# A change to a kernel

A Trainium2 kernel in raw Bass. Each change is traced through the code before it is run; then its result is given, and at the end why.

## The inputs

From the reference program:

~~~python
D_MODEL = 1024
BATCH = 1
SEQ = 128
DEPTH = 2
DEC_BATCH = 1
DEC_SEQ = 512
PAST_LEN = 128
GRID_W = 64
N_MIXERS = 2
N_MLA = (DEPTH + 1) // 2
N_CONV = DEPTH // 2
N_HEADS = 8
Q_LORA = 512
KV_LORA = 256
QK_NOPE = 128
QK_ROPE = 64
QK_DIM = QK_NOPE + QK_ROPE
V_DIM = 128
ROPE_THETA = 10000.0
CONV_WIDTH = 31
CONV_PAD = (CONV_WIDTH - 1) // 2
D_FF = ((8 * D_MODEL // 3 + 255) // 256) * 256
Q_BLOCK = 128
EPS = 1e-6
kernel_name = "hybrid_mla_conformer_diffusion_step"
_drawn_inputs = setup_inputs
def setup_inputs(seed: int = 0) -> dict:
    key = jax.random.key(seed)
    ks = iter(jax.random.split(key, 64))
    f32 = jnp.float32
    def w(shape, fan_in, mult=1.0):
        return jax.random.normal(next(ks), shape, f32) * (mult * fan_in ** -0.5)
    def gain(shape):
        return 1.0 + 0.02 * jax.random.normal(next(ks), shape, f32)
    def bias(shape):
        return 0.01 * jax.random.normal(next(ks), shape, f32)
    D = D_MODEL
    return {
        "x_prompt": jax.random.normal(next(ks), (BATCH, SEQ, D), f32),
        "x_sample": jax.random.normal(next(ks), (DEC_BATCH, DEC_SEQ, D), f32),
        "cache_ckv": jax.random.normal(next(ks), (DEC_BATCH, N_MLA, PAST_LEN, KV_LORA), f32),
        "cache_kpe": jax.random.normal(next(ks), (DEC_BATCH, N_MLA, PAST_LEN, QK_ROPE), f32),
        "c": jax.random.normal(next(ks), (DEC_BATCH, D), f32),
        "c_ctx": jax.random.normal(next(ks), (D,), f32),
        "w_mod": w((DEPTH, D, 6 * D), D, 0.5),
        "b_mod": bias((DEPTH, 6 * D)),
        "norm_mix": gain((DEPTH, D)),
        "norm_ffn": gain((DEPTH, D)),
        "mla_w_dq": w((N_MLA, D, Q_LORA), D),
        "mla_q_norm": gain((N_MLA, Q_LORA)),
        "mla_w_uq": w((N_MLA, Q_LORA, N_HEADS * QK_DIM), Q_LORA),
        "mla_w_dkv": w((N_MLA, D, KV_LORA + QK_ROPE), D),
        "mla_kv_norm": gain((N_MLA, KV_LORA)),
        "mla_w_ukv": w((N_MLA, KV_LORA, N_HEADS * (QK_NOPE + V_DIM)), KV_LORA),
        "mla_q_hnorm": gain((N_MLA, QK_DIM)),
        "mla_k_hnorm": gain((N_MLA, QK_DIM)),
        "mla_w_o": w((N_MLA, N_HEADS * V_DIM, D), N_HEADS * V_DIM),
        "conv_w_pw1": w((N_CONV, D, 2 * D), D),
        "conv_b_pw1": bias((N_CONV, 2 * D)),
        "conv_w_dw": w((N_CONV, CONV_WIDTH, D), CONV_WIDTH),
        "conv_b_dw": bias((N_CONV, D)),
        "conv_ln_g": gain((N_CONV, D)),
        "conv_ln_b": bias((N_CONV, D)),
        "conv_w_pw2": w((N_CONV, D, D), D),
        "conv_b_pw2": bias((N_CONV, D)),
        "ffn_w_gate": w((DEPTH, D, D_FF), D),
        "ffn_w_up": w((DEPTH, D, D_FF), D),
        "ffn_w_down": w((DEPTH, D_FF, D), D_FF),
    }
def setup_inputs(seed=0):
    import zlib
    import numpy as np
    out = dict(_drawn_inputs(seed))
    spreads = {}
    factors = {'cache_ckv': 6.065,
     'cache_kpe': 8.0,
     'b_mod': 4.171,
     'norm_mix': 2.968,
     'norm_ffn': 6.611,
     'mla_q_norm': 8.0,
     'mla_kv_norm': 2.949,
     'mla_q_hnorm': 8.0,
     'mla_k_hnorm': 8.0,
     'conv_b_pw1': 64.0,
     'conv_b_dw': 52.423,
     'conv_ln_g': 64.0,
     'conv_ln_b': 64.0,
     'conv_b_pw2': 64.0}
    for name, (base, spread) in spreads.items():
        noise = np.random.default_rng([zlib.crc32(name.encode()), seed]).standard_normal(out[name].shape)
        drawn = base * np.exp(spread * noise) if base else spread * noise
        out[name] = __import__('jax').numpy.asarray(drawn.astype(out[name].dtype))
    for name, factor in factors.items():
        out[name] = (out[name] * factor).astype(out[name].dtype)
    return out
~~~

## The kernel

This version passes the check below. Parts that the changes do not touch are left out, as marked.

~~~python
from contextlib import ExitStack
import numpy as np
import concourse.bass as bass
from concourse import mybir
P = 128
F32 = mybir.dt.float32
F32R = mybir.dt.float32r
I32 = mybir.dt.int32
ALU = mybir.AluOpType
ACT = mybir.ActivationFunctionType
CTX, LAT = 128, 512
TOK = CTX + LAT
PAST = 128
KEYS = CTX + PAST + LAT
D = 1024
KT = D // P
HALF = TOK // 2
HEADS, NOPE, ROPE, VD = 8, 128, 64, 128
QK = NOPE + ROPE
QL, KVL = 512, 256
QLT, KVT = QL // P, KVL // P
FF = 2816
FT = FF // P
TAPS, PAD = 31, 15
# ... lines 25 to 33 left out
QT = TOK // P
NKT = KEYS // P
# ... lines 36 to 41 left out
V1 = {"b_mod": 0, "norm_mix": 96, "norm_ffn": 112}
# ... lines 43 to 47 left out
def rope_tables():
# ... lines 49 to 53 left out
    cos = np.concatenate([np.cos(ar), np.cos(ar), np.cos(ac), np.cos(ac)], axis=1).T
    sin = np.concatenate([np.sin(ar), np.sin(ar), np.sin(ac), np.sin(ac)], axis=1).T
    rot = np.zeros((P, P), np.float32)
    q = ROPE // 4
    for b in range(0, P, ROPE // 2):
        for i in range(q):
# ... lines 60 to 68 stand in the diff
HOLD = 12
LAST_DOWN = (1, len(DOWN_K) - 1)
Y_GROUPS = ((0, 4), (4, 7), (7, 8))
# ... lines 72 to 78 stand in the diff
    o += [("qn", 0), ("rb", "ck"), ("pe", 0), "kpstat", ("kn", 0), "kprot", "ctxout", ("rot", 0), ("hstat", 0), ("v", 0), ("rk", 0)]
    for h in range(HEADS):
        o += [("s", h, t) for t in range(QT)]
        more = h + 1 < HEADS
# ... lines 83 to 92 stand in the diff
    def ffn(l):
        r = norm(f"ffn{l}")
        for step, (kind, a, _) in enumerate(ffn_steps()):
            mh = [("mh", step - 1)] if l == 0 and step else []
            if kind == "pair":
# ... lines 98 to 119 left out
def program(nc, x_prompt, x_sample, cache_ckv, cache_kpe, c, c_ctx, w_mod, b_mod, norm_mix, norm_ffn,
# ... lines 121 to 127 left out
    with ctx:
# ... lines 129 to 134 left out
        def sb(name, shape, at, dt=F32):
            return nc.alloc_sbuf_tensor_at(name, shape, dt, offset=at)
        R_X, R_HH, R_HL = region(KT * TOK * 4), region(KT * TOK * 4), region(KT * TOK * 4)
        R_HID = region(2 * HID_SLOTS * TOK * 4)
        R_RAW, R_WH, R_WL = region(2 * UNIT * 4), region(2 * UNIT * 4), region(2 * UNIT * 4)
        R_MOD = region(2 * 1024 * 4)
        R_T = [region(TOK * 4) for _ in range(8)]
        R_P, R_PE = region(4 * TOK * 4 + CTX * 4), region(2 * TOK * 4)
        X = sb("X", [P, KT, TOK], R_X)
        HH = sb("HH", [P, KT, TOK], R_HH, F32R)
        HL = sb("HL", [P, KT, TOK], R_HL, F32R)
        HIDH = sb("HIDH", [P, HID_SLOTS, TOK], R_HID, F32R)
        HIDL = sb("HIDL", [P, HID_SLOTS, TOK], R_HID + HID_SLOTS * TOK * 4, F32R)
        RAW = sb("RAW", [P, 2, UNIT], R_RAW)
        WH = sb("WH", [P, 2, UNIT], R_WH, F32R)
# ... lines 150 to 159 stand in the diff
        TMP = [sb(f"TMP{i}", [P, TOK], R_T[2 + i]) for i in range(2)]
        ACTV = [sb(f"ACTV{i}", [P, TOK], R_T[4 + i]) for i in range(2)]
        SCALED = [TMP[0], TMP[1], SQ[0]]
        LNSQ = [SQ[0], SQ[1], TMP[0], TMP[1]]
        SUM = sb("SUM", [P, TOK], R_T[6])
        RSTD = sb("RSTD", [P, TOK], R_T[7])
        XROWS = sb("XROWS", [P, QT, D], R_HID)
        CROWS = sb("CROWS", [P, KVL + P], R_P)
        TAPROWS = sb("TAPROWS", [TAPS, D], R_P + 2048)
        CQH = sb("CQH", [P, QLT, TOK], R_HID, F32R)
        CQL = sb("CQL", [P, QLT, TOK], R_HID + 10240, F32R)
        CKH = sb("CKH", [P, KVT, KEYS], R_HID + 20480, F32R)
        CKL = sb("CKL", [P, KVT, KEYS], R_HID + 26624, F32R)
# ... lines 173 to 180 left out
        KPSQ = sb("KPSQ", [P, KEYS], R_P + 5120)
        ROPET = sb("ROPET", [P, LAT], R_P + 8192)
        KPRAW = sb("KPRAW", [P, KEYS], R_PE)
        ROPEQ = sb("ROPEQ", [P, LAT], R_T[6] + KEYS * 4)
        RK = sb("RK", [P, KEYS], R_T[6])
        KSQ = sb("KSQ", [P, KEYS], R_T[0])
# ... lines 187 to 199 left out
        QSQ, PEG = TMP[1], TMP[0]
        PESQ = sb("PESQ", [P, TOK], R_MOD + 5376)
# ... lines 202 to 204 left out
        DIAGN = sb("DIAGN", [P, QT, P], R_T[4])
# ... lines 206 to 218 left out
        def small(name, shape, dt=F32):
            n = 4
            for s in shape[1:]:
                n *= s
            at = region((n + 31) // 32 * 32)
            return sb(name, shape, at, dt)
        EYE = small("EYE", [P, P])
        ROT = small("ROT", [P, P])
        ONES = small("ONES", [P, P])
# ... lines 228 to 234 stand in the diff
        GQK = small("GQK", [P, 1])
        RS = small("RS", [P, 4, 12])
        RSI = small("RSI", [P, 12], I32)
        KPSS = small("KPSS", [P, NKT])
        RQ = [small(f"RQ{i}", [P, QT]) for i in range(2)]
        LNSS = small("LNSS", [P, QT])
        HST = small("HST", [P, 12])
        MAX8 = small("MAX8", [P, QT])
        NB8 = small("NB8", [P, QT])
# ... lines 244 to 248 left out
        def sem(name):
            if name not in sems:
                sems[name] = ctx.enter_context(nc.semaphore(name))
            return sems[name]
        mm_done = sem("mm_done")
# ... lines 254 to 256 left out
        mods_landed = [sem(f"mods_landed{i}") for i in range(MOD_SLOTS)]
        moda_landed = [sem(f"moda_landed{i}") for i in range(ROW_SLOTS)]
        bgw_landed = [sem(f"bgw_landed{i}") for i in range(BG_SLOTS)]
        def tile2(name):
            s = T[name] % 4
            return PS[:, 2 * s:2 * s + 2, :]
        def free_of(name):
            return tile_read[T[name] % 4]
        def filled(eng, name):
            eng.wait_ge(mm_done, T[name] + 1)
        def was_read(eng, name):
            eng.wait_ge(free_of(name), T[name] // 4 + 1)
        def tap_done(eng, n):
            i = max(t for t in range(KT) if TAP0[t] <= n)
            j = n - TAP0[i]
            if j == PE_TAPS[i] - 1:
                filled(eng, ("cv", i))
            else:
# ... lines 275 to 284 stand in the diff
            return w[:, c0:c0 + n].rearrange("(k p) n -> p k n", p=P)
        units = []
        def full(kt, w, c0):
            return (kt * 256, [(lambda r, kt=kt: r[:, 0:kt * 256].rearrange("p (k n) -> p k n", k=kt), cols(w, c0))])
        for m in range(0, QLT, 2):
            units.append((("dq", m), *full(KT, w_dq[0], m * P)))
        units.append((("dkv", 0), *full(KT, w_dkv[0], 0)))
        dup = [(lambda r, i=i: r[:, 0:KT * P].rearrange("p (k n) -> p k n", k=KT)[:, :, i * ROPE:(i + 1) * ROPE],
                cols(w_dkv[0], KVL, ROPE)) for i in range(2)]
# ... lines 294 to 333 left out
        NORMS, DIAGS, nsum, ndiag = {}, {}, 0, 0
# ... lines 335 to 341 left out
        for n, tiles in (("mix0", KT), ("cq", QLT), ("ck", KVT), ("ffn0", KT), ("mix1", KT), ("ln", KT), ("ffn1", KT)):
# ... lines 343 to 345 left out
        n_vec, n_late = [0], [0]
        block = ctx.enter_context(nc.Block())
        @block.sync
        def _(sp):
            def vec(dst, src):
                sp.dma_start(dst, src).then_inc(sem("vec_landed"), 16)
                n_vec[0] += 16
            def late(dst, src):
                sp.dma_start(dst, src).then_inc(sem("late_landed"), 16)
                n_late[0] += 16
            rows = lambda a: a.rearrange("(r p) -> r p", p=P)
            flat = lambda a: a.rearrange("l n -> (l n)")
            sp.dma_start(EYE[:], const["eye"]).then_inc(sem("eye_landed"), 16)
# ... lines 359 to 372 left out
            late(CROWS[:, 0:KVL], cache_ckv[0, 0])
            for i in range(2):
                late(CROWS[:, KVL + i * ROPE:KVL + (i + 1) * ROPE], cache_kpe[0, 0])
            for i, (name, _, pieces) in enumerate(units):
                if name == ("head", 0):
                    filled(sp, "mods")
                    sp.dma_start(COS[:], const["cos"]).then_inc(sem("rope_landed"), 16)
                    sp.dma_start(SIN[:], const["sin"]).then_inc(sem("rope_landed"), 16)
                if name == ("wo", 0):
# ... lines 382 to 387 stand in the diff
                    was_read(sp, "ctxout")
                    sp.dma_start(new_ckv[0, 0], CKOUT[:, 0:KVL]).then_inc(sem("stored"), 16)
                    sp.dma_start(new_kpe[0, 0], CKOUT[:, KVL:]).then_inc(sem("stored"), 16)
            for a, b in Y_GROUPS:
                was_read(sp, ("y", b - 1))
                ys = slice(a * P, b * P)
                sp.dma_start(y_prompt[0][:, ys], YROWS[:, 0, ys]).then_inc(sem("y_stored"), 16)
                sp.dma_start(y_sample[0].rearrange("(t p) d -> p t d", p=P)[:, :, ys], YROWS[:, 1:QT, ys]).then_inc(sem("y_stored"), 16)
            sp.wait_ge(sem("stored"), 32)
# ... lines 397 to 407 stand in the diff
                    row_used(pool, i - ROW_SLOTS)
                j, k = divmod(i, KT)
                pool.dma_start(MODA[i % ROW_SLOTS][:], w_mod[0, k * P:(k + 1) * P, 2 * D + j * 512:2 * D + (j + 1) * 512]).then_inc(moda_landed[i % ROW_SLOTS], 16)
            filled(pool, ("o", HEADS - 1, 2))
            pool.wait_ge(sem("stored"), 32)
            def half_rows(i):
                j, k = divmod(i, KT)
                l, c0 = divmod(FIRST_BG * D + j * 512, 6 * D)
                pool.dma_start(BGW[i % BG_SLOTS][:], w_mod[l, k * P:(k + 1) * P, c0:c0 + 512]).then_inc(bgw_landed[i % BG_SLOTS], 16)
# ... lines 417 to 433 left out
            for k in range(KT // 2):
                pool.wait_ge(sem("sq_made"), SQ_BASE["ln"] + 2 * k + 2)
                a, b = LNSQ[2 * k % 4][:], LNSQ[2 * k % 4 + 1][:]
                nc.gpsimd.tensor_tensor(a, a, b, ALU.add).then_inc(sem("ln_pair"), 1)
        @block.tensor
        def _(pe):
            mm = nc.tensor.matmul
            n_unit = [0]
            def begin(name):
                n = T[name]
                if n >= 4:
                    pe.wait_ge(tile_read[n % 4], n // 4)
                return tile2(name)
# ... lines 447 to 498 left out
            def stat(n, before=0, after=0):
# ... lines 500 to 507 left out
            def spread(name, diags, first):
                ps = begin(name)
                for t, d in enumerate(diags):
                    pe.wait_ge(sem("diag_ready"), first + t + 1)
                    ins = mm(ps[:, t // 3, (t % 3) * P:(t % 3 + 1) * P], ONES[:], d, start=True, stop=True)
                ins.then_inc(mm_done, 1)
            diagn = [DIAGN[:, t, :] for t in range(QT)]
            tr = nc.tensor.transpose
            pe.wait_ge(sem("eye_landed"), 16)
            pe.wait_ge(sem("vec_landed"), n_vec[0])
            pe.wait_ge(sem("ones_set"), 1)
            ps = begin("vec")
            tr(ps[:, 0, 0:P], ROWS[:], EYE[:])
            tr(ps[:, 0, P:P + NV2], ROWS2[:], EYE[0:NV2, 0:NV2]).then_inc(mm_done, 1)
            pe.wait_ge(sem("x_landed"), 32)
            for k in range(KT):
                ps = begin(("x", k))
                for t in range(QT):
# ... lines 526 to 558 stand in the diff
                w = unit_begin(("dq", m))
                if m == 0:
                    pair([("dq", 0), ("dq", 1)], w, HH, HL, h_wait(APPLY["mix0"]))
                    continue
                for j in range(2):
# ... lines 564 to 578 left out
            def rotate_keys():
                ps = begin("kprot")
                pe.wait_ge(sem("kpg_ready"), 1)
                mm(ps[:, 0, :], ROT[:], KPSQ[:, KEYS - LAT:KEYS], start=True, stop=True).then_inc(mm_done, 1)
            def cache_rows():
# ... lines 584 to 586 left out
                tr(ps[:, 0, KVL:KVL + ROPE], KPRAW[0:ROPE, 0:CTX], EYE[0:ROPE, 0:ROPE]).then_inc(mm_done, 1)
            def queries(h):
                w = unit_begin(("head", h))
                product(("qn", h), w, 0, QLT, P, CQH, CQL).then_inc(mm_done, 1)
                if h == 0:
                    spread(("rb", "ck"), diagn, DIAGS["ck"])
                if h % 2 == 0:
                    product(("pe", h), w, 1024, QLT, P, CQH, CQL).then_inc(mm_done, 1)
            def keys(h):
                s = U[("head", h)] % 2
                product(("kn", h), (WH[:, s, :], WL[:, s, :]), 512, KVT, 256, CKH, CKL, n=KEYS // 2).then_inc(mm_done, 1)
            def rotate_queries(h):
                if h % 2 == 0:
# ... lines 600 to 637 stand in the diff
            def values(h):
                s = U[("head", h)] % 2
                ps = begin(("v", h))
                for t in range(NKT):
                    o = ps[:, t // 3, (t % 3) * P:(t % 3 + 1) * P]
                    for k in range(KVT):
# ... lines 644 to 649 left out
            def scores(h, t):
                ps = begin(("s", h, t))
                lo, hi = (0, ROPE) if h % 2 == 0 else (ROPE, P)
# ... lines 653 to 660 left out
            def turn(h, t):
                ps = begin(("pt", h, t))
                pe.wait_ge(sem("prob_ready"), QT * h + t + 1)
                if t == 0:
                    tr(ps[:, 0, 0:P], PROBC[:], EYE[:]).then_inc(mm_done, 1)
# ... lines 666 to 688 left out
            pe.wait_ge(sem("ck_ready"), KVT)
# ... lines 690 to 696 left out
            for h in range(HEADS):
# ... lines 698 to 700 left out
                for t in range(QT):
                    scores(h, t)
                more = h + 1 < HEADS
                if more:
                    queries(h + 1)
# ... lines 706 to 714 stand in the diff
                if h < N_ROWS:
                    turn_rows(h)
                if more:
                    values(h + 1)
                    key_spread(h + 1)
# ... lines 720 to 828 left out
        def _(act):
# ... lines 830 to 832 left out
            def round_units(upto):
                while n_hi[0] <= min(upto, len(units) - 1):
                    u = n_hi[0]
                    act.wait_ge(raw_landed[u % 2], landed[u])
                    if u >= 2:
                        filled(act, unit_last[u - 2])
                    n = units[u][1]
                    A(WH[:, u % 2, 0:n], RAW[:, u % 2, 0:n], ACT.Copy).then_inc(hi_done, 1)
                    n_hi[0] += 1
            def square(norm, m, src, tiles=KT):
# ... lines 843 to 847 left out
                A(dst, src, ACT.Square).then_inc(sem("sq_made"), 1)
            def spread_copy(name, dst, n):
# ... lines 850 to 852 left out
                A(dst[:, 3 * P:n * P], ps[:, 1, 0:(n - 3) * P], ACT.Copy).then_inc(free_of(name), 1)
            def apply(norm, l, half):
                for k in range(KT):
                    act.wait_ge(sem("t_ready"), KT * APPLY[norm] + k + 1)
                    for a, b, s in SEGS:
                        ins = A(HH[:, k, a:b], SCALED[k % 3][:, a:b], ACT.Identity,
                                bias=MODV[:, l, s, 24 * half + k:24 * half + k + 1])
                    ins.then_inc(sem("part_hi"), 1)
# ... lines 861 to 880 stand in the diff
                    round_units(U[("dq", m)] + 1)
                filled(act, ("dq", m))
                square("cq", m, tile2(("dq", m))[:, :, 0:HALF], QLT)
                A(row2(CQRAW[:, m, :]), tile2(("dq", m))[:, :, 0:HALF], ACT.Copy).then_inc(free_of(("dq", m)), 1)
            round_units(U[("dkv", 0)] + 1)
            for m in range(KVT):
                filled(act, ("dkv", m))
                square("ck", m, tile2(("dkv", m))[:, :, 0:HALF], KVT)
                A(row2(CKRAW[:, m, :]), tile2(("dkv", m))[:, :, 0:HALF], ACT.Copy).then_inc(free_of(("dkv", m)), 1)
            spread_copy(("rb", "cq"), RSTD, QT)
            round_units(U[("dkv", 2)] + 1)
            for m in range(QLT):
                act.wait_ge(sem("cq_t"), m + 1)
                A(CQH[:, m, :], TMP[m % 2][:], ACT.Copy).then_inc(sem("cq_hi"), 1)
            n = ("dkv", KVT)
            filled(act, n)
            for bank, a, b, t, s in PSEGS:
                to = t if s == 0 else t + PAST
# ... lines 899 to 905 stand in the diff
                n = ("qn", h)
                filled(act, n)
                if h == 0:
                    filled(act, ("rb", "ck"))
                A(row2(QNH[:]), tile2(n)[:, :, 0:HALF], ACT.Copy, scale=GQK[:, 0:1])
                A(row2(QSQ[:]), tile2(n)[:, :, 0:HALF], ACT.Square).then_inc(sem("qn_hi"), 1)
                if h % 2 == 0:
                    n = ("pe", h)
                    filled(act, n)
                    A(row2(PESQ[:]), tile2(n)[:, :, 0:HALF], ACT.Square).then_inc(sem("pe_sq"), 1)
            def keys(h):
# ... lines 917 to 920 left out
                A(k2(KNH[:]), tile2(n)[:, :, 0:KEYS // 2], ACT.Copy).then_inc(sem("kn_hi"), 1)
                if h % 2 == 0:
                    act.wait_ge(sem("q_rotated"), h // 2 + 1)
                    A(QPH[:], PEG[:], ACT.Copy).then_inc(sem("qp_hi"), 1)
            def values(h):
                n = ("v", h)
                filled(act, n)
                A(VH[:].rearrange("p (b j) v -> p b (j v)", b=2), tile2(n)[:, :, 0:3 * P], ACT.Copy).then_inc(sem("v_hi"), 1)
            def round_output(k):
                was_read(act, ("o", k, 2))
                A(OH[:, k, :], O[:, k, :], ACT.Copy).then_inc(sem("o_hi"), 1)
            queries(0)
            spread_copy(("rb", "ck"), RSTD, QT)
            for m in range(KVT):
                act.wait_ge(sem("ck_t"), m + 1)
                A(CKH[:, m, 0:CTX], CKRAW[:, m, 0:CTX], ACT.Copy)
                A(CKH[:, m, CTX + PAST:KEYS], CKRAW[:, m, CTX:TOK], ACT.Copy).then_inc(sem("ck_hi"), 1)
            act.wait_ge(sem("kp_rotated"), 1)
            A(KPH[:], KPSQ[:], ACT.Copy).then_inc(sem("kp_hi"), 1)
            keys(0)
            filled(act, "ctxout")
            A(CKOUT[:], tile2("ctxout")[:, 0, 0:KVL + ROPE], ACT.Copy).then_inc(free_of("ctxout"), 1)
            values(0)
            spread_copy(("rk", 0), RK, NKT)
            for h in range(HEADS):
# ... lines 946 to 952 left out
                for t in range(QT):
                    n = ("pt", h, t)
                    filled(act, n)
                    if t == 0:
                        A(PTCH[:], tile2(n)[:, 0, 0:P], ACT.Copy).then_inc(sem("pt_hi"), 1)
                    else:
                        g, c0 = (t - 1) // 2, (t - 1) % 2 * P
                        for bank, k0, k1 in ((0, 0, 3), (1, 3, 5)):
                            ins = A(PTH[:, g, k0:k1, c0:c0 + P],
                                    tile2(n)[:, bank, 0:(k1 - k0) * P].rearrange("p (k q) -> p k q", q=P), ACT.Copy)
                        ins.then_inc(sem("pt_hi"), 1)
                if h + 1 < HEADS:
                    keys(h + 1)
                else:
                    round_units(U[("wo", 0)])
                    for k in range(HEADS - 1):
# ... lines 969 to 975 stand in the diff
                    a, b = ((0, CTX), (CTX, CTX + 256), (CTX + 256, TOK))[g]
                    A(O[:, h, a:b], tile2(n)[:, 0, 0:b - a], ACT.Copy).then_inc(free_of(n), 1)
                if h + 1 < HEADS:
                    values(h + 1)
                    spread_copy(("rk", h + 1), RK, NKT)
# ... lines 981 to 987 left out
            def half_scale(l, steps):
                for i in range(n_bg[0], n_bg[0] + steps * (l == 0)):
                    act.wait_ge(sem("bgw_first"), i + 1)
                    w = BGW[i % BG_SLOTS][:]
                    A(w, w, ACT.Copy, scale=SC[:, i % KT, 1:2]).then_inc(sem("bgw_scaled"), 1)
                n_bg[0] += steps * (l == 0)
            def ffn(l):
# ... lines 995 to 997 left out
                for kind, a, f0 in ffn_steps():
                    if kind == "pair":
                        round_units(U[("gate", l, a)] + 1)
                        half_scale(l, 2)
                        for j in range(2):
# ... lines 1003 to 1006 left out
                            A(row2(ACTV[j][:]), tile2(n)[:, :, 0:HALF], ACT.Silu).then_inc(free_of(n), 1)
                        round_units(U[("up", l, a)] + 1)
                        half_scale(l, 2)
                        for j in range(2):
                            was_read(act, ("up", l, a + j))
                            A(HIDH[:, (a + j) % HID_SLOTS, :], TMP[j][:], ACT.Copy).then_inc(sem("hid_hi"), 1)
# ... lines 1013 to 1023 left out
            def output_copy(k):
# ... lines 1025 to 1028 left out
                ins.then_inc(free_of(n), 1)
            ffn(0)
            A(WTH[:], WTAP[:], ACT.Copy).then_inc(sem("wth_ready"), 1)
            spread_copy(("rb", "mix1"), RSTD, QT)
            apply("mix1", 1, 0)
            def tap_diagonals(i):
                for j in range(PE_TAPS[i]):
# ... lines 1036 to 1039 left out
                    A(TDL[:, n % DIAG_SLOTS, :], EYE[:], ACT.Copy, scale=WTL[:, i, j:j + 1]).then_inc(sem("tap_lo"), 1)
            def gated(i):
                was_read(act, ("a", i))
                A(GPH[i % 2][:], GP[i % 2][:], ACT.Copy).then_inc(sem("gp_hi"), 1)
# ... lines 1044 to 1046 left out
            for i in range(KT):
# ... lines 1048 to 1051 left out
                c0 = V2["b_pw1"] + KT + i
                A(row2(ACTV[i % 2][:]), tile2(n)[:, :, 0:HALF], ACT.Sigmoid, bias=VT2[:, c0:c0 + 1]).then_inc(free_of(n), 1)
# ... lines 1054 to 1064 left out
            for k in range(KT):
# ... lines 1066 to 1068 left out
                c0 = V2["ln_b"] + k
                A(ACTV[k % 2][:], SCALED[k % 3][:], ACT.Silu, bias=VT2[:, c0:c0 + 1]).then_inc(sem("swish"), 1)
                act.wait_ge(sem("swish"), k + 1)
                A(HH[:, k, :], ACTV[k % 2][:], ACT.Copy).then_inc(sem("part_hi"), 1)
# ... lines 1073 to 1080 left out
        def _(dve):
# ... lines 1082 to 1085 left out
                ins.then_inc(sem("dve_chain"), 1)
                dve.wait_ge(sem("dve_chain"), n_chain[0])
            def split_units(upto):
                while n_lo[0] <= min(upto, len(units) - 1):
                    u = n_lo[0]
                    dve.wait_ge(hi_done, u + 1)
                    n = units[u][1]
                    V.tensor_tensor(WL[:, u % 2, 0:n], RAW[:, u % 2, 0:n], WH[:, u % 2, 0:n].bitcast(F32),
                                    ALU.subtract).then_inc(lo_done, 1)
                    n_lo[0] += 1
            def add_sum(m, a, b):
                if n_add[0] and m > 1:
                    dve.wait_ge(sem("sq_added"), n_add[0])
                V.tensor_tensor(SUM[:], a if m == 1 else SUM[:], b, ALU.add).then_inc(sem("sq_added"), 1)
# ... lines 1100 to 1105 left out
            def rsqrt(n):
                link(V.tensor_scalar(RSI[:, 0:n], RS[:, 0, 0:n].bitcast(I32), 1, None, ALU.arith_shift_right))
                link(V.tensor_scalar(RS[:, 1, 0:n].bitcast(I32), RSI[:, 0:n], -1.0, 1597463007.0, ALU.mult, ALU.add))
                for _ in range(3):
# ... lines 1110 to 1112 left out
                    link(V.scalar_tensor_tensor(out=RS[:, 1, 0:n], in0=RS[:, 3, 0:n], scalar=1.5, in1=RS[:, 1, 0:n],
                                                op0=ALU.add, op1=ALU.mult))
            def norm(n, dim):
                filled(dve, ("stat", n))
                s = ("stat", n)
                V.tensor_scalar(RS[:, 0, 0:QT], tile2(s)[:, 0, 0:QT], 1.0 / dim, EPS, ALU.mult, ALU.add).then_inc(free_of(s), 1)
                was_read(dve, s)
                inverse_root()
            def inverse_root():
# ... lines 1122 to 1139 stand in the diff
                                                     in1=VT1[:, g0:g0 + KT], op0=ALU.add, op1=ALU.mult)
                    link(ins)
            def half_steps(l, steps):
                for i in range(n_bg[0], n_bg[0] + steps * (l == 0)):
                    j, k = divmod(i, KT)
# ... lines 1145 to 1158 left out
            def apply(norm_name, l, half):
# ... lines 1160 to 1169 left out
                for k in range(KT):
# ... lines 1171 to 1175 left out
                    for a, b, s in SEGS:
                        ins = V.scalar_tensor_tensor(out=HL[:, k, a:b], in0=SCALED[k % 3][:, a:b],
                                                     scalar=MODV[:, l, s, 24 * half + k:24 * half + k + 1],
                                                     in1=HH[:, k, a:b].bitcast(F32), op0=ALU.add, op1=ALU.subtract)
                    ins.then_inc(sem("h_ready"), 1)
            def residual(n, m, l, which):
                filled(dve, n)
                for bank, a, b, t, s in PSEGS:
                    g = MODV[:, l, s, 8 * which + m:8 * which + m + 1]
# ... lines 1185 to 1191 stand in the diff
            V.tensor_copy(VT2[:], ps[:, 0, P:P + NV2]).then_inc(free_of("vec"), 1)
            for k in range(KT):
                n = ("x", k)
                filled(dve, n)
                V.tensor_copy(X[:, k, 0:3 * P], tile2(n)[:, 0, 0:3 * P])
                V.tensor_copy(X[:, k, 3 * P:TOK], tile2(n)[:, 1, 0:2 * P]).then_inc(free_of(n), 1)
                if k >= 1:
                    add_square("mix0", k - 1)
            add_square("mix0", KT - 1)
# ... lines 1201 to 1217 stand in the diff
                    split_units(U[("dq", m)] + 1)
                add_square("cq", m, QLT)
            split_units(U[("dkv", 0)] + 1)
            for m in range(KVT):
                if m == 1:
                    filled(dve, ("stat", "cq"))
# ... lines 1224 to 1243 left out
            def queries(h):
# ... lines 1245 to 1247 left out
                V.scalar_tensor_tensor(out=row2(QNL[:]), in0=tile2(n)[:, :, 0:HALF], scalar=GQK[:, 0:1],
                                       in1=row2(QNH[:]).bitcast(F32), op0=ALU.mult, op1=ALU.subtract).then_inc(free_of(n), 1)
                if h % 2 == 0:
                    n = ("pe", h)
                    dve.wait_ge(sem("pe_sq"), h // 2 + 1)
                    V.tensor_scalar(row2(PEG[:]), tile2(n)[:, :, 0:HALF], VT2[:, V2["gq_pe"]:V2["gq_pe"] + 1], None,
                                    ALU.mult).then_inc(free_of(n), 1)
            def keys(h):
                n = ("kn", h)
                dve.wait_ge(sem("kn_hi"), h + 1)
                k2 = lambda r: r.rearrange("p (b t) -> p b t", b=2)
                V.tensor_tensor(k2(KNL[:]), tile2(n)[:, :, 0:KEYS // 2], k2(KNH[:]).bitcast(F32),
                                ALU.subtract).then_inc(free_of(n), 1)
                if h % 2 == 0:
                    n = ("rot", h)
                    filled(dve, n)
                    V.tensor_tensor(ROPEQ[:], tile2(n)[:, 0, :], SIN[:], ALU.mult).then_inc(free_of(n), 1)
# ... lines 1265 to 1267 left out
                    V.tensor_tensor(PEG[:, CTX:TOK], PEG[:, CTX:TOK], ROPEQ[:], ALU.add).then_inc(sem("q_rotated"), 1)
# ... lines 1269 to 1273 left out
            def head_norm(h):
# ... lines 1275 to 1277 left out
                V.tensor_tensor(HST[:, QT:QT + NKT], tile2(n)[:, 0, QT:QT + NKT], KPSS[:], ALU.add).then_inc(free_of(n), 1)
# ... lines 1279 to 1282 left out
                for t in range(NKT):
                    V.tensor_scalar(DIAGK[t][:], EYE[:], RS[:, 1, QT + t:QT + t + 1], None, ALU.mult).then_inc(sem("diag_ready"), 1)
            def values(h):
# ... lines 1286 to 1288 left out
                V.tensor_tensor(v2(VL[:]), tile2(n)[:, :, 0:3 * P], v2(VH[:]).bitcast(F32), ALU.subtract).then_inc(free_of(n), 1)
# ... lines 1290 to 1305 left out
            V.tensor_copy(KPSS[:], tile2("kpstat")[:, 0, 0:NKT]).then_inc(free_of("kpstat"), 1)
            was_read(dve, "kpstat")
            V.tensor_scalar(KPSQ[:], KPRAW[:], VT2[:, V2["gk_pe"]:V2["gk_pe"] + 1], None, ALU.mult).then_inc(sem("kpg_ready"), 1)
# ... lines 1309 to 1311 left out
            V.tensor_tensor(ROPET[:], tile2("kprot")[:, 0, :], SIN[:], ALU.mult).then_inc(free_of("kprot"), 1)
            was_read(dve, "kprot")
            late = KPSQ[:, KEYS - LAT:KEYS]
            link(V.tensor_tensor(late, late, COS[:], ALU.mult))
            V.tensor_tensor(late, late, ROPET[:], ALU.add).then_inc(sem("kp_rotated"), 1)
# ... lines 1317 to 1323 left out
            for h in range(HEADS):
                was_read(dve, ("rk", h))
                def peak(t):
# ... lines 1327 to 1332 left out
                    V.tensor_tensor_reduce(out=o, in0=i0, in1=i1, scale=1.0, scalar=-3.0e38, op0=ALU.mult, op1=ALU.max,
                                           accum_out=MAX8[:, t:t + 1]).then_inc(free_of(n), 1)
# ... lines 1335 to 1349 left out
                for t in range(QT):
                    n = ("pt", h, t)
                    dve.wait_ge(sem("pt_hi"), QT * h + t + 1)
                    if t == 0:
                        V.tensor_tensor(PTCL[:], tile2(n)[:, 0, 0:P], PTCH[:].bitcast(F32), ALU.subtract).then_inc(free_of(n), 1)
                    else:
                        g, c0 = (t - 1) // 2, (t - 1) % 2 * P
# ... lines 1357 to 1360 left out
                        ins.then_inc(free_of(n), 1)
# ... lines 1362 to 1389 left out
            def ffn(l):
# ... lines 1391 to 1393 left out
                for step, (kind, a, f0) in enumerate(ffn_steps()):
                    if kind == "pair":
# ... lines 1396 to 1401 left out
                        for j in range(2):
# ... lines 1403 to 1405 left out
                            V.tensor_tensor(row2(TMP[j][:]), tile2(n)[:, :, 0:HALF], row2(ACTV[j][:]), ALU.mult).then_inc(free_of(n), 1)
# ... lines 1407 to 1418 left out
            V.tensor_tensor(WTL[:], WTAP[:], WTH[:].bitcast(F32), ALU.subtract).then_inc(sem("taps_split"), 1)
# ... lines 1420 to 1422 left out
            def gated(i):
# ... lines 1424 to 1433 left out
                ins.then_inc(free_of(n), 1)
# ... lines 1435 to 1443 left out
            def taps(i, first, end):
# ... lines 1445 to 1449 left out
            def joined(i):
# ... lines 1451 to 1455 left out
                ins.then_inc(free_of(n), 1)
# ... lines 1457 to 1474 left out
            for i in range(KT):
                V.scalar_tensor_tensor(out=row2(Y[:, i, :]), in0=tile2("mu")[:, :, 0:HALF], scalar=-1.0 / D,
                                       in1=row2(Y[:, i, :]), op0=ALU.mult, op1=ALU.add).then_inc(sem("y_centred"), 1)
            V.tensor_copy(MAX8[:, 0:1], tile2("mu")[:, 0, 0:1]).then_inc(free_of("mu"), 1)
            filled(dve, ("stat", "ln"))
            V.tensor_reduce(out=LNSS[:], in_=tile2(("stat", "ln"))[:, 0, 0:QT * KT // 2].rearrange("p (t k) -> p t k", k=KT // 2),
                            op=ALU.add, axis=mybir.AxisListType.X).then_inc(free_of(("stat", "ln")), 1)
# ... lines 1482 to 1523 left out
~~~

## The check

Each version is built for the chip and then run in the instruction-level simulator with its race detector on. The run must end, and the outputs must be finite and agree with the reference within bounds. A version can fail by a data race, a semaphore race, a deadlock, NaN or inf, wrong values, a read of memory that it has not written, or a refusal by the build. The simulator fills memory that was never written with NaN and refuses most reads of bytes that still belong to an earlier tile.

## Change 1, to the kernel above

~~~diff
--- before.py
+++ after.py
@@ -60,9 +60,11 @@
             rot[b + q + i, b + i] = -1.0
             rot[b + i, b + q + i] = 1.0
     return (np.concatenate([cos, cos]).astype(np.float32), np.concatenate([sin, sin]).astype(np.float32), rot)
+COLG = 32
+GROUPS = P // COLG
 N_ROWS = 6
 ROW_SLOTS = 4
-MOD_SLOTS = 7
+MOD_SLOTS = KT
 FIRST_BG = 5
 N_HALF = 2 * (12 - FIRST_BG)
 BG_SLOTS = 6
@@ -72,7 +74,7 @@
 def tile_order():
     o = ["vec"] + [("x", k) for k in range(KT)]
     norm = lambda n: [("stat", n), ("rb", n)]
-    o += [("stat", "mix0"), ("mrow", 0), ("mrow", 1), ("rb", "mix0"), "taps", "cache", "mods"]
+    o += [("stat", "mix0"), ("rb", "mix0"), "late", "mrow", "mods"]
     o += [("dq", m) for m in range(QLT)]
     o += [("dkv", 0), ("stat", "cq"), ("dkv", 1), ("rb", "cq"), ("dkv", 2), ("stat", "ck")]
     even = lambda h, n: [(n, h)] if h % 2 == 0 else []
@@ -83,10 +85,10 @@
         if more:
             o += [("qn", h + 1), *even(h + 1, "pe")]
         o += [("pt", h, t) for t in range(QT)]
+        ma, mb = ([("ma", h)], [("mb", h)]) if h < N_ROWS else ([], [])
         if more:
-            o += [("kn", h + 1), *even(h + 1, "rot"), ("hstat", h + 1)]
-        ma, mb = ([("ma", h)], [("mb", h)]) if h < N_ROWS else ([], [])
-        o += ma + [("o", h, g) for g in range(3)] + mb
+            o += [*even(h + 1, "rot"), ("kn", h + 1), ("hstat", h + 1), *ma]
+        o += [("o", h, g) for g in range(3)] + mb
         if more:
             o += [("v", h + 1), ("rk", h + 1)]
     o += [("wo", m) for m in range(KT)]
@@ -150,10 +152,11 @@
         WL = sb("WL", [P, 2, UNIT], R_WL, F32R)
         MODS_A = sb("MODS_A", [P, 5, 2 * D], R_HH)
         MODS_B = sb("MODS_B", [P, 2, 2 * D], R_HID + 32768)
-        MODS = [MODS_A[:, i] for i in range(5)] + [MODS_B[:, i] for i in range(2)]
-        MROW = sb("MROW", [2, 2 * D], R_MOD)
+        MODS_C = sb("MODS_C", [P, 2 * D], R_MOD)
+        MODS = [MODS_A[:, i] for i in range(5)] + [MODS_B[:, i] for i in range(2)] + [MODS_C[:]]
+        MROW = sb("MROW", [P, 512], R_T[2])
         MODA = [sb(f"MODA{i}", [P, 512], (R_WH, R_WL)[i // 2] + (i % 2 * UNIT + 1536) * 4) for i in range(ROW_SLOTS)]
-        MROWA = sb("MROWA", [2, 512], R_HH + 7 * TOK * 4)
+        MROWA = sb("MROWA", [P, 512], R_HH + 7 * TOK * 4)
         BGW = [sb(f"BGW{i}", [P, 512], R_MOD + 2048 * i if i < 4 else R_P + 8192 + 2048 * (i - 4)) for i in range(BG_SLOTS)]
         BGACC = [sb(f"BGACC{i}", [P, 2, 512], R_P + 4096 * i) for i in range(2)]
         SQ = [sb(f"SQ{i}", [P, TOK], R_T[i]) for i in range(2)]
@@ -228,7 +231,8 @@
         VT1 = small("VT1", [P, P])
         VT2 = small("VT2", [P, NV2])
         WTAP = small("WTAP", [P, KT, TAPS])
-        SC = small("SC", [P, KT, 2])
+        SC = small("SC", [P, KT, COLG])
+        PICK = small("PICK", [P, 2])
         MODV = small("MODV", [P, 2, 2, 48])
         GAIN = small("GAIN", [P, 2, 2, 2, KT])
         GB = small("GB", [P, 2, KT])
@@ -275,10 +279,10 @@
                 eng.wait_ge(sem("tap_used"), TAP0[i] - i + j + 1)
         def row_used(eng, i):
             j, k = divmod(i, KT)
-            if k == KT - 1:
+            if k >= GROUPS:
                 filled(eng, ("ma", j))
             else:
-                eng.wait_ge(sem("rows_used"), (KT - 1) * j + k + 1)
+                eng.wait_ge(sem("rows_used"), j + 1)
         def row2(ap):
             return ap.rearrange("p (b t) -> p b t", b=2)
         def cols(w, c0, n=256):
@@ -382,6 +386,8 @@
                     filled(sp, ("rk", HEADS - 1))
                 if i >= 2:
                     sp.wait_ge(lo_done, i - 1)
+                else:
+                    sp.wait_ge(mods_landed[(3, KT - 1)[i]], 16)
                 for view, src in pieces:
                     sp.dma_start(view(RAW[:, i % 2, :]), src).then_inc(raw_landed[i % 2], 16)
                 if name == ("head", 2):
@@ -397,11 +403,8 @@
             sp.wait_ge(sem("y_stored"), 32 * len(Y_GROUPS))
         @block.gpsimd
         def _(pool):
-            pool.wait_ge(sem("vec_landed"), n_vec[0])
             for k in range(KT):
-                if k >= MOD_SLOTS:
-                    pool.wait_ge(sem("mods_used"), k - MOD_SLOTS + 1)
-                pool.dma_start(MODS[k % MOD_SLOTS], w_mod[0, k * P:(k + 1) * P, 0:2 * D]).then_inc(mods_landed[k % MOD_SLOTS], 16)
+                pool.dma_start(MODS[k], w_mod[0, k * P:(k + 1) * P, 0:2 * D]).then_inc(mods_landed[k], 16)
             filled(pool, ("dkv", 1))
             for i in range(N_ROWS * KT):
                 if i >= ROW_SLOTS:
@@ -526,33 +529,30 @@
                     ins = tr(ps[:, t // 3, (t % 3) * P:(t % 3 + 1) * P], XROWS[:, t, k * P:(k + 1) * P], EYE[:])
                 ins.then_inc(mm_done, 1)
             pe.wait_ge(sem("sc_ready"), 2)
-            rows = [begin(("mrow", i)) for i in range(2)]
+            def late_rows():
+                pe.wait_ge(sem("late_landed"), n_late[0])
+                ps = begin("late")
+                for k in range(KT):
+                    tr(ps[:, 0, k * TAPS:(k + 1) * TAPS], TAPROWS[:, k * P:(k + 1) * P], EYE[0:TAPS, 0:TAPS])
+                for j in range(KVT + 1):
+                    ins = tr(ps[:, 1, j * P:(j + 1) * P], CROWS[:, j * P:(j + 1) * P], EYE[:])
+                ins.then_inc(mm_done, 1)
+            rows = begin("mrow")
             for k in range(KT):
                 if k == KT // 2:
                     stat("mix0")
-                pe.wait_ge(mods_landed[k % MOD_SLOTS], 16 * (k // MOD_SLOTS + 1))
+                if k == KT - 2:
+                    spread(("rb", "mix0"), diagn, DIAGS["mix0"])
+                    late_rows()
+                pe.wait_ge(mods_landed[k], 16)
                 for i in range(4):
-                    ins = mm(rows[i // 2][0:2, i % 2, :], SC[:, k, :], MODS[k % MOD_SLOTS][:, i * 512:(i + 1) * 512],
+                    ins = mm(rows[COLG * i:COLG * (i + 1), 0, :], SC[:, k, :], MODS[k][:, i * 512:(i + 1) * 512],
                              start=(k == 0), stop=(k == KT - 1))
-                    if k == KT - 1 and i % 2:
-                        ins.then_inc(mm_done, 1)
-                if k < KT - 1:
-                    ins.then_inc(sem("mods_used"), 1)
-            spread(("rb", "mix0"), diagn, DIAGS["mix0"])
-            pe.wait_ge(sem("late_landed"), n_late[0])
-            ps = begin("taps")
-            for k in range(KT):
-                ins = tr(ps[:, 0, k * TAPS:(k + 1) * TAPS], TAPROWS[:, k * P:(k + 1) * P], EYE[0:TAPS, 0:TAPS])
-            ins.then_inc(mm_done, 1)
-            ps = begin("cache")
-            for j in range(KVT + 1):
-                ins = tr(ps[:, 0, j * P:(j + 1) * P], CROWS[:, j * P:(j + 1) * P], EYE[:])
             ins.then_inc(mm_done, 1)
             ps = begin("mods")
-            for i in range(2 * KT):
-                if i % KT == 0:
-                    was_read(pe, ("mrow", i // KT))
-                ins = tr(ps[:, 0, 2 * i:2 * i + 2], MROW[:, i * P:(i + 1) * P], EYE[0:2, 0:2])
+            was_read(pe, "mrow")
+            for i in range(4):
+                ins = tr(ps[:, 0, i * P:(i + 1) * P], MROW[:, i * P:(i + 1) * P], EYE[:])
             ins.then_inc(mm_done, 1)
             h_wait = lambda n: (lambda k: pe.wait_ge(sem("h_ready"), KT * n + k + 1))
             for m in range(0, QLT, 2):
@@ -600,38 +600,32 @@
                     ps = begin(("rot", h))
                     was_read(pe, ("pe", h))
                     mm(ps[:, 0, :], ROT[:], PEG[:, CTX:TOK], start=True, stop=True).then_inc(mm_done, 1)
-            def head_stat(h, half=None):
+            def head_stat(h):
                 lo, hi = (0, ROPE) if h % 2 == 0 else (ROPE, P)
                 ps = begin(("hstat", h))
                 pe.wait_ge(sem("qn_hi"), h + 1)
                 pe.wait_ge(sem("pe_sq"), h // 2 + 1)
-                if half is not None:
-                    rows = begin(("ma", half))
-                for k in range(KT):
-                    if half is not None and k < KT - 1:
-                        modulate(rows, half, k)
-                    for t in ((0,), (1,), (2,), (3, 4), (5, 6), (7, 8), (9, 10), ())[k]:
-                        o = ps[:, 0, t:t + 1]
-                        if t < QT:
-                            mm(o, QSQ[:, t * P:(t + 1) * P], ONES[:, 0:1], start=True, stop=False)
-                            mm(o, PESQ[lo:hi, t * P:(t + 1) * P], ONES[lo:hi, 0:1], start=False, stop=True)
-                        else:
-                            if t == QT:
-                                pe.wait_ge(sem("kn_hi"), h + 1)
-                            ins = mm(o, KSQ[:, (t - QT) * P:(t - QT + 1) * P], ONES[:, 0:1], start=True, stop=True)
+                for t in range(QT):
+                    o = ps[:, 0, t:t + 1]
+                    mm(o, QSQ[:, t * P:(t + 1) * P], ONES[:, 0:1], start=True, stop=False)
+                    mm(o, PESQ[lo:hi, t * P:(t + 1) * P], ONES[lo:hi, 0:1], start=False, stop=True)
+                pe.wait_ge(sem("kn_hi"), h + 1)
+                for t in range(NKT):
+                    ins = mm(ps[:, 0, QT + t:QT + t + 1], KSQ[:, t * P:(t + 1) * P], ONES[:, 0:1], start=True, stop=True)
                 ins.then_inc(mm_done, 1)
-                if half is not None:
-                    modulate(rows, half, KT - 1)
-            def modulate(ps, j, k):
-                i = KT * j + k
-                pe.wait_ge(moda_landed[i % ROW_SLOTS], 16 * (i // ROW_SLOTS + 1))
-                ins = mm(ps[0:2, 0, :], SC[:, k, :], MODA[i % ROW_SLOTS][:], start=(k == 0), stop=(k == KT - 1))
-                ins.then_inc(sem("rows_used") if k < KT - 1 else mm_done, 1)
+            def modulate(ps, j, step):
+                for g in range(GROUPS):
+                    i = KT * j + GROUPS * step + g
+                    pe.wait_ge(moda_landed[i % ROW_SLOTS], 16 * (i // ROW_SLOTS + 1))
+                    ins = mm(ps[COLG * g:COLG * (g + 1), 0, :], SC[:, GROUPS * step + g, :], MODA[i % ROW_SLOTS][:],
+                             start=(step == 0), stop=(step == 1))
+                ins.then_inc(mm_done if step else sem("rows_used"), 1)
             def turn_rows(j):
                 ps = begin(("mb", j))
+                pe.wait_ge(sem("pick_made"), 1)
                 was_read(pe, ("ma", j))
                 for i in range(4):
-                    ins = tr(ps[:, 0, 2 * i:2 * i + 2], MROWA[:, i * P:(i + 1) * P], EYE[0:2, 0:2])
+                    ins = mm(ps[:, 0, 2 * i:2 * i + 2], MROWA[:, i * P:(i + 1) * P], PICK[:], start=True, stop=True)
                 ins.then_inc(mm_done, 1)
             def key_spread(h):
                 spread(("rk", h), [d[:] for d in DIAGK], DIAGS[("rk", h)])
@@ -706,9 +700,14 @@
                 for t in range(QT):
                     turn(h, t)
                 if more:
+                    rotate_queries(h + 1)
+                    if h < N_ROWS:
+                        rows = begin(("ma", h))
+                        modulate(rows, h, 0)
                     keys(h + 1)
-                    rotate_queries(h + 1)
-                    head_stat(h + 1, h if h < N_ROWS else None)
+                    head_stat(h + 1)
+                    if h < N_ROWS:
+                        modulate(rows, h, 1)
                 was_read(pe, ("v", h))
                 for g in range(3):
                     weighted(h, g)
@@ -861,20 +860,19 @@
             act.dma_start(XROWS[:, 0, :], x_prompt[0]).then_inc(sem("x_landed"), 16)
             act.dma_start(XROWS[:, 1:QT, :], x_sample[0].rearrange("(t p) d -> p t d", p=P)).then_inc(sem("x_landed"), 16)
             was_read(act, "vec")
+            act.wait_ge(sem("sc_zero"), 1)
             A(SC[:, :, 0], VT2[:, V2["c_ctx"]:V2["c_ctx"] + KT], ACT.Silu).then_inc(sem("sc_ready"), 1)
             A(SC[:, :, 1], VT2[:, V2["c"]:V2["c"] + KT], ACT.Silu).then_inc(sem("sc_ready"), 1)
             for k in range(KT):
                 was_read(act, ("x", k))
                 square("mix0", k, X[:, k, :])
-            round_units(1)
-            for i in range(2):
-                filled(act, ("mrow", i))
-                A(MROW[:, i * D:(i + 1) * D].rearrange("p (b n) -> p b n", b=2), tile2(("mrow", i))[0:2, :, :],
-                  ACT.Copy).then_inc(free_of(("mrow", i)), 1)
             spread_copy(("rb", "mix0"), RSTD, QT)
-            filled(act, "cache")
-            ps = tile2("cache")
-            A(CKH[:, :, CTX:CTX + PAST], ps[:, 0, 0:KVL].rearrange("p (j t) -> p j t", j=KVT), ACT.Copy).then_inc(sem("cache_hi"), 1)
+            filled(act, "late")
+            ps = tile2("late")
+            A(CKH[:, :, CTX:CTX + PAST], ps[:, 1, 0:KVL].rearrange("p (j t) -> p j t", j=KVT), ACT.Copy).then_inc(sem("cache_hi"), 1)
+            round_units(0)
+            filled(act, "mrow")
+            A(MROW[:], tile2("mrow")[:, 0, :], ACT.Copy).then_inc(free_of("mrow"), 1)
             apply("mix0", 0, 0)
             for m in range(QLT):
                 if m % 2 == 0:
@@ -899,7 +897,7 @@
                 ins = A(KPRAW[:, to:to + b - a], tile2(n)[:, bank, a:b], ACT.Copy)
             ins.then_inc(free_of(n), 1)
             was_read(act, n)
-            was_read(act, "cache")
+            was_read(act, "late")
             A(KPSQ[:], KPRAW[:], ACT.Square).then_inc(sem("kpsq_ready"), 1)
             def queries(h):
                 round_units(U[("head", min(h + 1, HEADS - 1))])
@@ -969,7 +967,7 @@
                         round_output(k)
                 if h < N_ROWS:
                     filled(act, ("ma", h))
-                    A(MROWA[:], tile2(("ma", h))[0:2, 0, :], ACT.Copy).then_inc(free_of(("ma", h)), 1)
+                    A(MROWA[:], tile2(("ma", h))[:, 0, :], ACT.Copy).then_inc(free_of(("ma", h)), 1)
                 for g in range(3):
                     n = ("o", h, g)
                     filled(act, n)
@@ -1122,18 +1120,26 @@
                 rsqrt(QT)
                 for t in range(QT):
                     V.tensor_scalar(DIAGN[:, t, :], EYE[:], RS[:, 1, t:t + 1], None, ALU.mult).then_inc(sem("diag_ready"), 1)
-            def mod_read_chunk(n, ch, t0, tiles, c0=0, give=True):
+            def first_chunk(ch):
+                src = tile2("mods")[:, 0, :].rearrange("p (i g c) -> p g i c", i=4, g=GROUPS)[:, 2 * ch:2 * ch + 2]
+                b = VT1[:, V1["b_mod"] + 8 * ch:V1["b_mod"] + 8 * ch + KT].rearrange("p (g i) -> p g i", g=2)
+                for s in range(2):
+                    ins = V.tensor_tensor(MODV[:, 0, s, 8 * ch:8 * ch + KT].rearrange("p (g i) -> p g i", g=2), src[:, :, :, s], b, ALU.add)
+                return ins
+            def mod_read_chunk(n, ch, t0, tiles):
                 l, j = divmod(ch, 6)
                 filled(dve, n)
-                src = tile2(n)[:, 0, c0:c0 + 2 * tiles].rearrange("p (k s) -> p k s", s=2)
+                src = tile2(n)[:, 0, 0:2 * tiles].rearrange("p (k s) -> p k s", s=2)
                 at = 8 * j + t0
                 b = VT1[:, V1["b_mod"] + 48 * l + at:V1["b_mod"] + 48 * l + at + tiles]
                 for s in range(2):
                     ins = V.tensor_tensor(MODV[:, l, s, at:at + tiles], src[:, :, s], b, ALU.add)
-                if give:
-                    ins.then_inc(free_of(n), 1)
-                if j in (1, 4) and t0 + tiles == KT:
+                ins.then_inc(free_of(n), 1)
+                if t0 + tiles == KT:
                     was_read(dve, n)
+                    mod_gains(l, j)
+            def mod_gains(l, j):
+                if j in (1, 4):
                     g0 = V1["norm_mix" if j == 1 else "norm_ffn"] + KT * l
                     for s in range(2):
                         ins = V.scalar_tensor_tensor(out=GAIN[:, l, j // 4, s, :], in0=MODV[:, l, s, 8 * j:8 * j + 8], scalar=1.0,
@@ -1185,7 +1191,11 @@
                     ins = V.scalar_tensor_tensor(out=X[:, m, t:t + b - a], in0=tile2(n)[:, bank, a:b], scalar=g,
                                                  in1=X[:, m, t:t + b - a], op0=ALU.mult, op1=ALU.add)
                 ins.then_inc(free_of(n), 1)
+            V.memset(SC[:], 0.0).then_inc(sem("sc_zero"), 1)
             V.memset(ONES[:], 1.0).then_inc(sem("ones_set"), 1)
+            dve.wait_ge(sem("eye_landed"), 16)
+            V.tensor_reduce(out=PICK[:], in_=EYE[:].rearrange("p (g c) -> p c g", g=GROUPS)[:, 0:2, :],
+                            op=ALU.add, axis=mybir.AxisListType.X).then_inc(sem("pick_made"), 1)
             filled(dve, "vec")
             ps = tile2("vec")
             V.tensor_copy(VT1[:], ps[:, 0, 0:P])
@@ -1201,17 +1211,19 @@
             was_read(dve, "vec")
             link(V.tensor_tensor(GQK[:], VT2[:, V2["gq"]:V2["gq"] + 1], VT2[:, V2["gk"]:V2["gk"] + 1], ALU.mult))
             norm("mix0", D)
-            split_units(1)
-            filled(dve, "taps")
-            V.tensor_copy(WTAP[:].rearrange("p k t -> p (k t)"), tile2("taps")[:, 0, 0:KT * TAPS]).then_inc(free_of("taps"), 1)
-            filled(dve, "cache")
+            filled(dve, "late")
+            V.tensor_copy(WTAP[:].rearrange("p k t -> p (k t)"), tile2("late")[:, 0, 0:KT * TAPS])
             dve.wait_ge(sem("cache_hi"), 1)
-            ps = tile2("cache")
-            V.tensor_tensor(CKL[:, :, CTX:CTX + PAST], ps[:, 0, 0:KVL].rearrange("p (j t) -> p j t", j=KVT),
+            ps = tile2("late")
+            V.tensor_tensor(CKL[:, :, CTX:CTX + PAST], ps[:, 1, 0:KVL].rearrange("p (j t) -> p j t", j=KVT),
                             CKH[:, :, CTX:CTX + PAST].bitcast(F32), ALU.subtract)
-            V.tensor_copy(KPRAW[:, CTX:CTX + PAST], ps[:, 0, KVL:KVL + P]).then_inc(free_of("cache"), 1)
-            for ch in range(2):
-                mod_read_chunk("mods", ch, 0, KT, 16 * ch, ch == 1)
+            V.tensor_copy(KPRAW[:, CTX:CTX + PAST], ps[:, 1, KVL:KVL + P]).then_inc(free_of("late"), 1)
+            split_units(0)
+            filled(dve, "mods")
+            first_chunk(0)
+            first_chunk(1).then_inc(free_of("mods"), 1)
+            was_read(dve, "mods")
+            mod_gains(0, 1)
             apply("mix0", 0, 0)
             for m in range(QLT):
                 if m % 2 == 0:
~~~

### Trace

**Step 1. Hunks in order.**
- Constants: COLG=32, GROUPS=4, MOD_SLOTS 7→8.
- `tile_order`: `stat, rb, late, mrow, mods` replaces seven tiles; in the head loop `rot` precedes `kn`, and `ma` follows `hstat`.
- Buffers: MODS_C at R_MOD; MROW `[P,512]` at R_T[2]; MROWA on 128 partitions.
- SC widened to 32 columns; PICK `[P,2]` added.
- `row_used`: one `rows_used` per half.
- sync: units 0 and 1 wait for mods_landed[3] and [7].
- Pool: `vec_landed` and `mods_used` waits removed.
- PE: column-tiled `mrow`, `late`, four transposes for `mods`; `head_stat` without rows; new `modulate`; `turn_rows` by PICK.
- ACT: `sc_zero` wait, `late`, `round_units(0)`, one MROW copy, full MROWA copy.
- DVE: `first_chunk`, `mod_gains`, SC memset, PICK, `late`, `split_units(0)`.

**Step 2. Tile numbers.** vec is 0, x are 1 to 8, stat 9, rb 10, late 11, mrow 12, mods 13. `filled` waits `mm_done >= T+1`, so PE must increment in this order. PE begins `mrow` first, but its only increment follows k=7. Stat completes at k=4, rb and late at k=6, then mrow, then mods: 9, 10, 11, 12, 13. The counts agree.

**Step 3. Slots.** `begin("mrow")` uses slot 0 and waits for 12//4=3 reads: vec, x3 and x7, all released by DVE. Stat is slot 1, rb slot 2, late slot 3, so none touches the open mrow bank. Mods (13, slot 1) waits for 3 reads there: x0, x4 and stat, the last released in `norm`. No cycle appears.

**Step 4. Could the early phase deadlock?** PE at k=6 waits for diag_ready. DVE produces it from stat, already complete at k=4, and waits for nothing of mrow first. `late_rows` needs late_landed, issued on sync before the units. ACT's `round_units(0)` needs unit 0, behind mods_landed[3]; Pool's eight loads wait for nothing. Unit 1 waits for mods_landed[7]. ACT then takes mrow, PE takes mods, DVE takes mods. Unit 1 is rounded later by `round_units(U[("dq", m)] + 1)`. Every wait has an earlier source.

**Step 5. Column tiles.** `rows[COLG * i:COLG * (i + 1), 0, :]` starts at partitions 0, 32, 64, 96, with lhsT `SC[:, k, :]` of 32 columns and N=512. The Trainium skill, on TensorE, puts the column tile at 0/32/64/96 by the output's start partition. Do four open groups in one bank clear one another? The skill's PSUM page states that `first_mm` clears the bank on the written quadrants only, so groups in different quadrants are independent; different column tiles may also write one bank together. All 128×512 elements are written, so the full copy reads no stale word.

**Step 6. SC.** Columns 2 to 31 need a writer: `V.memset(SC[:], 0.0)` increments sc_zero, ACT waits for it before both Silu writes, and PE waits for sc_ready 2. The order is transitive. `half_scale` still takes column 1.

**Step 7. Values of the first chunks.** MROW[32g+c, n] is column 512g+n. Transpose i puts it at `ps[p, 128i+32g+c]`, which is column 128(4g+i)+p. `first_chunk` reads `(i g c)`, takes g = 2ch, 2ch+1, and stores at 8ch + 4g'+i. For ch=1, g=2, i=0 that is column 1024 and MODV index 8, as required. Bias uses the same order. `was_read(dve, "mods")` precedes `mod_gains(0, 1)`, which reads chunk 1 after the last add has completed.

**Step 8. MODS_C and MROW bytes.** MODS_C is 8192 bytes and R_MOD is 2*1024*4 = 8192. Later printed users (PESQ, BGW) follow mods through `filled` chains. MROW takes 2048 of the 2560 bytes of TMP[0]. ACT writes it after mrow; DVE's apply overwrites TMP[0] only after `filled(dve, "mods")`, when the transposes have finished. Where ROWS lies is left out; the printed lines place no early reader or writer in R_MOD.

**Step 9. Tile `late`.** Taps take 248 columns of bank 0 and cache rows 384 of bank 1. ACT reads bank 1 while DVE reads bank 0; DVE reads bank 1 only after cache_hi. The release is on DVE's last copy, and ACT's later KPSQ write, which overlaps TAPROWS, follows `was_read(act, "late")`.

**Step 10. Modulation rows.** At j=0, step 0 uses i=0..3 and increments rows_used to 1; step 1 uses i=4..7 and increments mm_done. Pool's i=4 checks i=0: rows_used>=1. Its i=8 checks i=4 with k=4, so `filled(("ma", 0))`. At the end i=47 checks 43: k=3, rows_used>=6, supplied by j=5. One increment after the fourth matmul is sound, since matmuls complete in order. Landed thresholds are 16*(i//4+1), with one load in flight per slot.

**Step 11. Head loop order.** PE runs rot, begins ma, step 0, kn, hstat, then step 1: increments are rot, kn, hstat, ma, matching the list. With h+1 odd, ma-4 is pt3; with h+1 even, it is pt4, whose release needs only ACT and DVE on pt. o0-4 for even h+1 is rot, released in DVE's keys after kn_hi, before any weighted result. mb-4 is ma, released by ACT. For h=6, ma and mb are empty in list and code alike. The part of DVE between peaks and pt is left out; rot needs only the release of pe there.

**Step 12. Sum across groups.** PICK[p,c] is the sum over g of EYE[p,32g+c], one where p%32=c. The matmul adds the four partial rows, covering k=4*step+g for k=0..7 once each. MROWA's rewrite at h+1 waits for `filled(("ma", h+1))`, after mb(h) on PE. It ends at 17920+2048 = 19968, inside 20480. pick_made orders PICK.

**Step 13. Operands and space.** tensor_reduce on `[P,2,4]` SBUF and tensor_tensor with one PSUM input are legal forms. Small memory grows by 960+32 bytes; HID_SLOTS and UNIT are unprinted, so no total can be formed.

**Step 14. Forecast.** No fault follows from the printed lines. The riskiest new access is the four quadrants accumulating in one bank, closed by disjoint output rows `COLG * i:COLG * (i + 1)` and the per-quadrant clear. The remaining doubts are the unseen place of ROWS against MODS_C, and the builder's acceptance of a start at partition 96. A pass is expected.

Verdict before the run: it passes the check (chance of passing: 80 in 100).

### Result

The version passed the check. It also gave the right result on a Trainium2 chip.

## Why change 1 passed

A near version failed with a data race:

~~~text
RaceCondition: Single-core race (core 0)
WRITE(DIAGN_120) without proper synchronization with prior op WRITE(MODS_C_59) that updates mods_landed7 to 16, but this WRITE only waited on mods_landed7 >= 0. The prior op is SDMA packets on SWDGE queue 0 (qPoolDynamic) engines 0,1,2,3,4,5,6,7,8,9,10,11,12,13,14,15 (#7 on engine 0).
Prior Instruction I-437 :  PL DMACopy out=[dt.float32@MODS_C_59_set:[[2048, 128], [1, 2048]]] in=[dt.float32@in_w_mod_set+5505024:[[6144, 128], [1, 2048]]] queue=qPoolDynamic mode=Copy oob_is_err=True cce_op=AluOpType.bypass single_packet=False ant_dge_precooked=False  update:S[mods_landed7]+=16
[cut]
~~~

From that version to this one:

~~~diff
--- before.py
+++ after.py
@@ -153,7 +153,7 @@
         MODS_A = sb("MODS_A", [P, 5, 2 * D], R_HH)
         MODS_B = sb("MODS_B", [P, 2, 2 * D], R_HID + 32768)
-        MODS_C = sb("MODS_C", [P, 2 * D], R_T[2])
+        MODS_C = sb("MODS_C", [P, 2 * D], R_MOD)
         MODS = [MODS_A[:, i] for i in range(5)] + [MODS_B[:, i] for i in range(2)] + [MODS_C[:]]
-        MROW = sb("MROW", [P, 512], R_MOD)
+        MROW = sb("MROW", [P, 512], R_T[2])
         MODA = [sb(f"MODA{i}", [P, 512], (R_WH, R_WL)[i // 2] + (i % 2 * UNIT + 1536) * 4) for i in range(ROW_SLOTS)]
         MROWA = sb("MROWA", [P, 512], R_HH + 7 * TOK * 4)
~~~

The place most easily broken is the home of the eighth weight tile. Pool loads all eight tiles with no wait, so `MODS_C` must lie where nothing else is written until its load has landed and PE has read it.

`MODS_C = sb("MODS_C", [P, 2 * D], R_MOD)` does that. It needs 2 × 1024 × 4 = 8192 bytes, exactly R_MOD. The printed later users, PESQ and BGW, are written only after tiles that PE completes after `mrow`.

The near version put it at `R_T[2]`. Each R_T region holds 2560 bytes, so with consecutive regions (their layout is left out) 8192 bytes run over R_T[2] to R_T[4] and 512 bytes into R_T[5]. `DIAGN` stands at `R_T[4]`. DVE writes it in `norm("mix0", D)` once `stat` is done, and PE issues `stat("mix0")` at k=4, having waited only for `mods_landed` 0 to 3. So `mods_landed7` was unordered with that write, as the message says: "only waited on mods_landed7 >= 0".

Of the two, now only `MROW` is at `R_T[2]`: 2048 of 2560 bytes, short of `DIAGN`, and written after `filled(act, "mrow")`. The deciding rule, that an engine's write over bytes that a DMA writes needs proper synchronization with that DMA, comes from the message; the addresses come from the code.

The trace in hindsight. The forecast was right. Step 8 decided it: 8192 bytes fit R_MOD exactly, and MROW takes 2048 of 2560 bytes. It did not name the early `DIAGN` write, the neighbour that makes the R_T placement dangerous, and step 14 ranked the four-quadrant accumulation as riskier. 

Recounts hold: mrow waits for 3 reads on slot 0, i=47 checks `rows_used` 6, MROWA ends at 19968, small memory grows by 992.

The result settles step 14's doubts: the builder took a start at partition 96, and no race with ROWS was reported. Steps 8, 11 and 13 leaned on left-out lines: the place of ROWS, the DVE part between peaks and pt, and the space total.

To carry over. When a buffer filled by an unwaited load moves onto shared regions, add up its bytes across the neighbouring regions and check that each early writer there waits for that load's semaphore, directly or through a chain.
